# A change to a kernel

A Trainium2 kernel in raw Bass. Each change is traced through the code before it is run; then its result is given, and at the end why.

## The inputs

From the reference program:

~~~python
D_MODEL = 1024
BATCH = 1
SEQ = 256
DEPTH = 1
D_MIX = D_MODEL
D_ATT = D_MIX // 2
ATT_HEAD_DIM = 64
ATT_HEADS = D_ATT // ATT_HEAD_DIM
D_MLSTM = D_MIX - D_ATT
MLSTM_HEADS = 4
MLSTM_HEAD_DIM = D_MLSTM // MLSTM_HEADS
IN_WIDTH = 3 * D_ATT + 4 * D_MLSTM + 2 * MLSTM_HEADS
MOBA_BLOCK = 256
MOBA_TOPK = 3
MOBA_Q_CHUNK = 32
ROPE_THETA = 10000.0
MLSTM_CHUNK = 128
CONV_WIDTH = 4
N_GROUPS = 4
EXPERTS_PER_GROUP = 8
N_EXPERTS = N_GROUPS * EXPERTS_PER_GROUP
TOP_K_EXPERTS = 2
D_EXPERT = 512
MOE_BLOCK_ROWS = 256
NORM_EPS = 1e-6
NEG_INF = -1e30
DEPTH_2 = 2
N_MEM = 256
EPS = 1e-6
SEQ_WIDTH = 2 * D_MODEL
XA_HEADS = 4
XA_HEAD_DIM = D_MODEL // XA_HEADS
XA_WIDTH = XA_HEADS * XA_HEAD_DIM
MIX_WIDTH = SEQ_WIDTH + XA_WIDTH
GLA_HEADS = 4
GLA_DK = (D_MODEL // 2) // GLA_HEADS
GLA_DV = SEQ_WIDTH // GLA_HEADS
GLA_RANK = 16
GLA_TAU = 16.0
GLA_CHUNK = 64
S5_GROUP = 16
S5_GROUPS = SEQ_WIDTH // S5_GROUP
S5_STATE = 64
S5_CHUNK = 128
S5_DT_MIN = 1e-3
S5_DT_MAX = 1e-1
def setup_inputs(seed=0):
    out = dict(first_inputs(seed))
    for name, value in second_inputs(seed + 1).items():
        if name != "x":
            out[name + "_2"] = value
    return out
def setup_inputs(seed=0):
    import zlib
    import numpy as np
    out = dict(_drawn_inputs(seed))
    spreads = {}
    factors = {'norm1_g': 5.428,
     'conv_b': 8.0,
     'attn_out_g': 7.101,
     'mlstm_out_g': 8.0,
     'norm2_g': 3.912,
     'b_rg': 8.0,
     'b_re': 7.808,
     'norm_w_2': 3.109,
     'mem_norm_w_2': 8.0,
     'gla_gate_bias_2': 2.916,
     'gla_out_norm_w_2': 6.811,
     's5_lam_re_2': 200.0,
     's5_b_glu_2': 64.0,
     'final_norm_w_2': 22.489,
     's5_lam_im_2': 25.304,
     's5_log_step_2': 27.68,
     's5_b_re_2': 35.664,
     's5_b_im_2': 35.544,
     's5_c_re_2': 35.08,
     's5_c_im_2': 35.136}
    for name, (base, spread) in spreads.items():
        noise = np.random.default_rng([zlib.crc32(name.encode()), seed]).standard_normal(out[name].shape)
        drawn = base * np.exp(spread * noise) if base else spread * noise
        out[name] = jnp.asarray(drawn.astype(out[name].dtype))
    for name, factor in factors.items():
        out[name] = (out[name] * factor).astype(out[name].dtype)
    return out
~~~

## The kernel

This version passes the check below. Parts that the changes do not touch are left out, as marked.

~~~python
from contextlib import ExitStack
import numpy as np
import concourse.bass as bass
from concourse import mybir
F32 = mybir.dt.float32
F32R = mybir.dt.float32r
BF16 = mybir.dt.bfloat16
I32 = mybir.dt.int32
U32 = mybir.dt.uint32
ALU = mybir.AluOpType
ACT = mybir.ActivationFunctionType
AX = mybir.AxisListType.X
P = 128
# ... lines 14 to 20 left out
RING = 3
TILE = 4096
PI = 3.1415925
TWO_PI = 2.0 * np.pi
# ... lines 25 to 28 left out
FRONT = ("A0", "A2", "A1", "A3", "Q", "K", "V", "U0", "A4", "U1", "A5", "VM", "OM", "A6", "A7", "M0", "A8", "A9",
# ... lines 30 to 32 left out
T_END_FIRST = len(FRONT)
T_GLA = T_END_FIRST + 1
T_GLA_OUT = T_GLA + 14
T_S5 = T_GLA_OUT + 6
# ... lines 37 to 64 left out
class Core:
    def __init__(self, nc, ctx, dram):
        self.nc, self.ctx, self.dram = nc, ctx, dram
        self.ring = self.sb("ring", [P, RING, TILE])
# ... lines 69 to 71 left out
        self.hT = self.sb("hT", [P, KD, TOK])
# ... lines 73 to 79 left out
        self.landed = [self.sem(f"weights_landed_{j}") for j in range(RING)]
        self.tile_done = self.sem("tile_done")
        self.stage_sems = []
    def sb(self, name, shape, dt=F32, ctx=None):
        return (ctx or self.ctx).enter_context(self.nc.sbuf_tensor(name, shape, dt))
    def sem(self, name):
        if self.stage_sems is None:
            return self.ctx.enter_context(self.nc.semaphore(name))
        self.stage_sems.append(self.nc.alloc_semaphore(name))
        return self.stage_sems[-1]
# ... lines 90 to 113 left out
def bc(ap, axis, n):
    ap = ap.unsqueeze(axis)
    shape = list(ap.shape)
    shape[axis] = n
    return ap.broadcast_to(shape)
def stream(k, sp, used_from, used_to):
    n0, n1 = used_from + RING, min(used_to + RING, T_END)
    def load(n, j):
        sp.wait_ge(k.tile_done, n - (RING - 1))
        sp.dma_start(k.ring[:, j, :], k.dram["weights"][n]).then_inc(k.landed[j], 16)
    body = (n1 - n0) // RING
    if body > 1:
        with sp.Fori(0, body) as i:
            for j in range(RING):
                sp.wait_ge(k.tile_done, i * RING + (n0 + j - (RING - 1)))
                sp.dma_start(k.ring[:, (n0 + j) % RING, :],
                             k.dram["weights"][bass.ds(i * RING + (n0 + j), 1)].rearrange("a p n -> (a p) n")
                             ).then_inc(k.landed[(n0 + j) % RING], 16)
        n0 += body * RING
    for n in range(n0, n1):
        load(n, n % RING)
# ... lines 135 to 144 left out
def range_reduce(dve, r, n, ang):
    dve.tensor_scalar(n, ang, 1.0 / TWO_PI, ROUND, ALU.mult, ALU.add)
    dve.drain()
    dve.tensor_scalar(n, n, -ROUND, None, ALU.add)
    dve.drain()
    dve.scalar_tensor_tensor(out=r, in0=n, scalar=-TWO_PI_A, in1=ang, op0=ALU.mult, op1=ALU.add)
    dve.drain()
    dve.scalar_tensor_tensor(out=r, in0=n, scalar=-TWO_PI_B, in1=r, op0=ALU.mult, op1=ALU.add)
    dve.drain()
    dve.scalar_tensor_tensor(out=r, in0=n, scalar=-TWO_PI_C, in1=r, op0=ALU.mult, op1=ALU.add)
    dve.drain()
    return dve.tensor_scalar(r, r, PI, -PI, ALU.min, ALU.max)
def quarter_turn(dve, r, n, angle):
    dve.tensor_scalar(n, angle, PI / 2, -TWO_PI, ALU.is_gt, ALU.mult)
    dve.tensor_scalar(r, angle, float(np.pi / 2), None, ALU.add)
    dve.drain()
    dve.tensor_tensor(r, r, n, ALU.add)
    dve.drain()
    return dve.tensor_scalar(r, r, PI, -PI, ALU.min, ALU.max)
class TwoBanks:
# ... lines 165 to 182 left out
    def full(self, p):
        if self.tile(p) is not None:
            return self.k.tile_done, self.tile(p) + 1
# ... lines 186 to 218 left out
        last = pe.matmul(banks.bank(p)[:, f:f + 1], part[:, f * P:(f + 1) * P], k.c("quarters")[:, 0:1],
                         start=True, stop=True)
# ... lines 221 to 226 left out
def stage_mix(k, a):
    nc, d = k.nc, k.dram
    with ExitStack() as ctx:
        sb = lambda n, s, dt=F32: k.sb(n, s, dt, ctx=ctx)
# ... lines 231 to 245 left out
        ang, red, redc, turns = (r1[:, 1024 + 64 * i:1088 + 64 * i].rearrange("p (t n) -> p t n", t=TT) for i in range(4))
# ... lines 247 to 282 left out
        with nc.Block() as block:
            @block.sync
            def _(sp):
# ... lines 286 to 308 left out
            def _(pe):
# ... lines 310 to 460 left out
            def _(act):
# ... lines 462 to 550 left out
            def _(pool):
                pool.memset(q4[:], 0.0).then_inc(q4_zeroed, 1)
                pool.wait_ge(x_summed, TT)
                rsqrt_mean(k, pool, rstd_x[:], ss_x[:], D).then_inc(x_rstd_ready, 1)
                pool.wait_ge(mem_summed, TT)
                rsqrt_mean(k, pool, rstd_m[:], ss_m[:], D).then_inc(mem_rstd_ready, 1)
                for i, (heads, width) in enumerate(((slice(0, 8), 64), (slice(8, 12), 128))):
                    pool.wait_ge(squares, i + 1)
                    pool.tensor_scalar(hr[:, :, heads], hs[:, :, heads], 1.0 / width, EPS, ALU.mult, ALU.add)
                    pool.drain()
                    for t in range(TT):
                        last = pool.tensor_tensor(out=hr[:, t, heads], in0=hr[:, t, heads],
                                                  in1=k.c("minus_half")[:, heads], op=ALU.pow)
                    last.then_inc(rstd_ready, 1)
            @block.vector
            def _(dve):
# ... lines 567 to 809 left out
def load_expert(k, sp, a, e, j):
    for h in range(2):
        at = slice(h * TILE // 2, (h + 1) * TILE // 2)
        ring = a["ring2"] if e == 0 else k.ring
        sp.dma_start(ring[:, j, at], k.dram["experts"][3 * e + j][:, at]).then_inc(a["expert_landed"][e][j][h], 16)
def stage_route(k, a):
    with ExitStack() as ctx:
        sb = lambda name, s, dt=F32: k.sb(name, s, dt, ctx=ctx)
# ... lines 818 to 836 left out
        with k.nc.Block() as block:
            @block.sync
            def _(sp):
# ... lines 840 to 857 left out
            def _(pe):
# ... lines 859 to 900 left out
            def _(pool):
                pool.memset(a["y"][:], 0.0)
                pool.memset(a["selT"][:], 0.0)
                pool.drain()
                pool.sem_inc(zeroed, 1)
                pool.wait_ge(summed, TT)
                rsqrt_mean(k, pool, rstd[:], ss[:], D).then_inc(rstd_ready, 1)
            @block.scalar
            def _(act):
# ... lines 910 to 932 left out
            def _(dve):
# ... lines 934 to 1020 left out
def stage_experts(k, a):
    S2, HALF = 2 * SLOTS, TILE // 2
    with ExitStack() as ctx:
        sb = lambda name, s, dt=F32: k.sb(name, s, dt, ctx=ctx)
# ... lines 1025 to 1032 left out
        landed, rings = a["expert_landed"], (a["ring2"], k.ring)
# ... lines 1034 to 1042 left out
        with k.nc.Block() as block:
            @block.sync
            def _(sp):
                n_pass = passes(sp)
                def load(b, step, tile):
                    for j in range(3):
                        sp.wait_ge(done, step * 3 + (j + 1 + DONE0))
                        for h in range(2):
                            at = slice(h * HALF, (h + 1) * HALF)
                            sp.dma_start(rings[b][:, j, at], tile(j)[:, at]).then_inc(landed[b][j][h], 16)
# ... lines 1053 to 1065 left out
            def _(pe):
# ... lines 1067 to 1131 left out
            def _(act):
                n_pass = passes(act)
                with act.Fori(0, n_pass) as p:
                    with act.Fori(0, N_EXP // 2) as i:
                        for b in range(2):
                            s = p * N_EXP + i * 2 + b
                            act.wait_ge(done, s * 3 + (2 + DONE0))
                            act.activation(gate[:], h_ps[lower, :], ACT.Silu).then_inc(silu_done, 1)
                            act.wait_ge(selT_done, s + 2)
                            act.copy(selT[:, b, :], selT_ps).then_inc(selT_ready, 1)
                            act.wait_ge(act_turned, s + 1)
                            act.copy(act_t[:], actT_ps).then_inc(act_t_ready, 1)
                            act.wait_ge(done, s * 3 + (3 + DONE0))
                            act.copy(y[:], y_ps).then_inc(y_ready, 1)
            @block.vector
            def _(dve):
# ... lines 1148 to 1176 left out
def stage_first_end(k, a):
    with ExitStack() as ctx:
# ... lines 1179 to 1186 left out
        with k.nc.Block() as block:
            @block.vector
            def _(dve):
# ... lines 1190 to 1209 left out
            def _(act):
                for t in range(TT):
                    for i, (sem, src, junk) in enumerate(((x_ready, k.x, sq), (xg_ready, xg, sq_g))):
                        act.wait_ge(sem, t + 1)
                        act.activation(junk[:, t], src[:, t], ACT.Square, accum_out=ss[:, t, i:i + 1]).then_inc(summed, 1)
                for t in range(TT):
                    act.wait_ge(*((half_done, 1) if t == 0 else (k.tile_done, T_END_FIRST + 1)))
                    act.activation(a["vm"][:, t, 512:1024], k.ps[:, 6 + t, :], ACT.Copy).then_inc(vm_out, 1)
            @block.gpsimd
            def _(pool):
                for t in range(TT):
                    pool.wait_ge(summed, 2 * t + 1)
                    mean, tiny, both, turn_by, keep_by = (stat[:, t, i:i + 1] for i in range(5))
                    pool.tensor_scalar(mean, ss[:, t, 0:1], 1.0 / D, EPS, ALU.mult, ALU.add)
                    pool.drain()
                    pool.tensor_scalar(tiny, mean, EPS, None, ALU.mult)
                    pool.tensor_tensor(out=keep_by, in0=mean, in1=k.c("minus_half")[:, 0:1], op=ALU.pow)
                    pool.wait_ge(summed, 2 * t + 2)
                    pool.tensor_scalar(both, ss[:, t, 1:2], 1.0 / D, None, ALU.mult)
                    pool.drain()
                    pool.tensor_tensor(both, both, tiny, ALU.add)
                    pool.drain()
                    pool.tensor_tensor(out=turn_by, in0=both, in1=k.c("minus_half")[:, 0:1], op=ALU.pow
                                       ).then_inc(rstd_ready, 1)
            @block.tensor
            def _(pe):
                k.wait_tile(pe, T_END_FIRST)
                w = k.slot(T_END_FIRST)
                def memory_half(t, kks):
                    for kk in kks:
                        last = pe.matmul(k.ps[:, 6 + t, :], k.memT[:, kk, t * P:(t + 1) * P], w[:, kk, :],
                                         start=(kk == 0), stop=(kk == KD - 1), skip_group_check=True)
                    return last
                memory_half(0, range(KD)).then_inc(half_done, 1)
                memory_half(1, range(KD // 2))
                for t in range(TT):
                    pe.wait_ge(scaled, t + 1)
                    for f in range(KD):
                        last = pe.transpose(tps[:, t, f // 4, f % 4], xn[:, t, f * P:(f + 1) * P], k.c("ident"))
                        if f % 4 == 3:
                            last.then_inc(turned, 1)
                memory_half(1, range(KD // 2, KD)).then_inc(k.tile_done, 1)
# ... lines 1252 to 1274 left out
class Strassen:
# ... lines 1276 to 1283 left out
    def sum_weights(self, eng, i):
        n = self.first + i
        b11, b12, b21, b22 = self.weights_of(i)
        t1, t2, t4 = self.weight_sums[i % 2]
        eng.wait_ge(self.k.landed[n % RING], 16 * (n // RING + 1))
        if i >= self.fresh:
            eng.wait_ge(self.k.tile_done, n - 1)
# ... lines 1291 to 1295 left out
        eng.tensor_tensor(t4, b21, t2, ALU.subtract).then_inc(self.weights_ready, 1)
    def factors(self, i, rows, row_sums):
# ... lines 1298 to 1300 left out
        t1, t2, t4 = self.weight_sums[i % 2]
# ... lines 1302 to 1312 left out
class GateTiles(Strassen):
    def __init__(self, k, rows, row_sums, weight_sums, ctx):
        super().__init__(k, "glu", T_GLU, weight_sums, 2)
        self.rows, self.row_sums = rows, row_sums
        self.rows_ready, self.bank_done, self.bank_read, self.gate_summed = (
            k.sem(f"glu_{n}") for n in ("rows_ready", "bank_done", "bank_read", "summed"))
# ... lines 1319 to 1326 left out
    def pe_tile(self, pe, i):
# ... lines 1328 to 1332 left out
        for p in self.PRODUCTS:
# ... lines 1334 to 1340 left out
            if p == self.PRODUCTS[-1]:
                last.then_inc(k.tile_done, 1)
# ... lines 1343 to 1362 left out
    def dve_last_bank(self, dve, n):
        c11, c12, _c21, _c22 = self.quarters_of(n)
        dve.wait_ge(self.k.tile_done, self.first + 2 * n + 2)
# ... lines 1366 to 1368 left out
        dve.sem_inc(self.gate_summed, 1)
# ... lines 1370 to 1375 left out
class TokenTiles(Strassen):
    def __init__(self, k, name, first, src, row_sums, weight_sums, quarters, spare):
# ... lines 1378 to 1380 left out
        (self.rows_ready, self.part_done, self.p1_out, self.c11_out, self.u2_out, self.c22_out, self.rest_out) = (
            k.sem(f"{name}_{n}") for n in ("rows_ready", "part_done", "p1_out", "c11_out", "u2_out", "c22_out", "rest_out"))
# ... lines 1383 to 1406 left out
    def pe_second(self, pe, i):
# ... lines 1408 to 1410 left out
        self.pe_products(pe, i, 1, ("p4", "p3"), False).then_inc(self.k.tile_done, 1)
# ... lines 1412 to 1426 left out
    def dve_rest(self, dve, i):
        _c11, c12, c21, _c22 = self.quarters(i)
        dve.wait_ge(self.k.tile_done, self.first + i + 1)
# ... lines 1430 to 1432 left out
class OutProjection(Strassen):
    def __init__(self, k, name, first, zT, bases, row_sums, weight_sums, ctx, fresh=2, sq=None):
# ... lines 1435 to 1437 left out
        self.rows_ready = [k.sem(f"{name}_out_rows_ready_{kb}") for kb in range(3)]
        self.bank_done = k.sem(f"{name}_out_bank_done")
        self.added = k.sem(f"{name}_out_added")
        self.summed = k.sem(f"{name}_out_squared")
# ... lines 1442 to 1445 left out
        self.rstd_ready = k.sem(f"{name}_out_rstd_ready")
# ... lines 1447 to 1459 left out
    def pe_tile(self, pe, i, products=Strassen.PRODUCTS):
# ... lines 1461 to 1466 left out
        for p in products:
# ... lines 1468 to 1472 left out
            if p == self.PRODUCTS[-1]:
                last.then_inc(k.tile_done, 1)
            elif self.ends(i) and p in ("p6", "p7", "p4"):
                last.then_inc(self.bank_done, 1)
    def dve_add(self, dve, n):
        x11, x12, x21, x22 = (self.k.x[:, t, n * 512 + TOK * h:n * 512 + TOK * h + TOK] for t in range(TT) for h in range(2))
        v, add = self.part[:], lambda x, y: dve.tensor_tensor(x, x, y, ALU.add)
# ... lines 1480 to 1498 left out
        dve.wait_ge(self.k.tile_done, self.first + max(i for i in range(6) if self.order[i][0] == n) + 1)
        add(x12, self.sum_of(n, "p3"))
        add(x11, self.sum_of(n, "p2")).then_inc(self.added, 1)
    def act_squares(self, act, n):
        for j, t in enumerate((1, 0)):
            act.wait_ge(self.added, 2 * n + j + 1)
            act.activation(self.sq[:], self.k.x[:, t, n * 512:(n + 1) * 512], ACT.Square,
                           accum_out=self.ss[:, t, n:n + 1]).then_inc(self.summed, 1)
            act.drain()
# ... lines 1508 to 1514 left out
def stage_gla_layer(k, a):
    with ExitStack() as ctx:
        sb = lambda n, s: k.sb(n, s, ctx=ctx)
# ... lines 1518 to 1525 left out
        decay, ss, rstd, junk = sb("decay", [P, 16]), sb("o_ss", [P, 8]), sb("o_rstd", [P, 8]), sb("o_sq", [P, 512])
# ... lines 1527 to 1530 left out
        lr, li, ls, th, red, redc, t1, t2, ar, ai = (sb(f"s5_{x}", [P, 64]) for x in (
# ... lines 1532 to 1537 stand in the diff
        small = pieces(qT[:], P) + pieces(kT[:], P) + pieces(endT[:].rearrange("p h t s -> p (h t) s"), P)
        small += [k.row("gla_bias").rearrange("p (k n) -> p k n", k=4)] + pieces(xqT[:], P)
        large = pieces(state[:], TOK) + pieces(eq[:], TOK) + pieces(qk[:], TOK) + pieces(ek[:], TOK)
        out = OutProjection(k, "gla", T_GLA_OUT, zT, (0, 4), (small[0:3], small[3:6], small[6:9]), (large[0:3], large[3:6]),
# ... lines 1542 to 1545 left out
        tiles = TokenTiles(k, "gla_tm", T_GLA, k.hT, pieces(xqT[:], P),
# ... lines 1547 to 1554 left out
        (low_in, half_done, z_silu, out_dve, out_act, r_done, rT_ready, g_pre, abs_ready, log_ready, g_ready, cum_done, exp_done,
         dec_ready, turned, qkT_ready, att_done, att_ready, upd_done, state_ready, tile_out, o_ready, o_copied, summed,
         rstd_ready, gated, o_turned, z_ready, scored, max_ready, xa_exp_done, p_ready, p_turned, pT_ready,
         xa_out) = (k.sem(n) for n in names)
        lam_in, dt_ready, args_ready, trig_ready, ab_ready, ab_turned, ab_copied, ab_out, s5_scaled, s5_turned = (
            k.sem(x) for x in ("lam_in", "dt_ready", "s5_args_ready", "s5_trig_ready", "s5_ab_ready", "s5_ab_turned",
# ... lines 1561 to 1574 left out
        def wait_half(engine, i):
            if i % 2:
                engine.wait_ge(k.tile_done, T_GLA + i // 2 + 1)
# ... lines 1578 to 1581 left out
        endT_ps = k.ps[:, 4, :].rearrange("p (h t s) -> p h t s", h=4, t=TT)
        cross_ps = k.ps[0:64, 0, :].rearrange("p (i s) -> p i s", i=8)
# ... lines 1584 to 1596 stand in the diff
                    m, h = T_GLA + i // 2, i % 2
                    if h == 0:
# ... lines 1599 to 1604 left out
                    if i < 2:
                        for kk in range(KD):
                            last = pe.matmul(bank, k.hT[:, kk, h * P:(h + 1) * P], w[:, kk, :],
# ... lines 1608 to 1613 left out
                    last.then_inc(k.tile_done if h else half_done, 1)
# ... lines 1615 to 1726 left out
                last.then_inc(xa_out, 1)
# ... lines 1728 to 1732 left out
                pe.wait_ge(ab_ready, 1)
                pe.wait_ge(out.added, 2)
                pe.transpose(k.ps[:, 0, 0:P], ab[:].rearrange("p c n -> p (c n)"), k.c("ident")).then_inc(ab_turned, 1)
# ... lines 1736 to 1744 left out
            def _(act):
# ... lines 1746 to 1763 left out
                act.activation(decay[:], k.ps[:, 0, 0:16], ACT.Exp).then_inc(exp_done, 1)
# ... lines 1765 to 1776 left out
                for i in range(6, TM_END):
                    silu(i)
                    if i < 8:
# ... lines 1780 to 1785 stand in the diff
                for i in range(8):
# ... lines 1787 to 1799 stand in the diff
                act.dma_start(k.dram["s5_ab_rows"].rearrange("c n p -> (c n) p"), ab_T[:]).then_inc(ab_out, 16)
                out.act_squares(act, 1)
            @block.gpsimd
            def _(pool):
                for i in range(1, TM_END):
# ... lines 1805 to 1810 stand in the diff
                def take(i):
# ... lines 1812 to 1820 left out
                dve.tensor_tensor(g, two(0), bc(k.row("gla_bias"), 1, TT), ALU.add)
# ... lines 1822 to 1888 left out
                dve.wait_ge(rstd_ready, 1)
# ... lines 1890 to 1895 stand in the diff
                    dve.wait_ge(z_silu, m + 1)
                    last = dve.tensor_tensor(o, o, z_tm[m], ALU.mult)
# ... lines 1898 to 1903 stand in the diff
                    dve.drain()
# ... lines 1905 to 1912 left out
                dve.reciprocal(rs[:], rs[:])
# ... lines 1914 to 1920 left out
                dve.wait_ge(xa_out, 1)
                z = zT[:, 16:24, :]
                dve.tensor_tensor(z, z, fm(hi), ALU.mult).then_inc(z_ready, 1)
# ... lines 1924 to 1971 stand in the diff
                out.dve_add(dve, 1)
                for j, t in enumerate((1, 0)):
# ... lines 1974 to 1976 left out
                for j, t in enumerate((1, 0)):
                    for b in range(2):
                        dve.wait_ge(s5_turned, 2 * j + b + 1)
                        dve.tensor_tensor(k.hT[:, 4 * b:4 * b + 4, t * P:(t + 1) * P], hT_ps[:, t, b],
                                          bc(gain[:, 4 * b:4 * b + 4], 2, P), ALU.mult)
def stage_s5_scan(k, a):
    with ExitStack() as ctx:
        sb = lambda name, s: k.sb(name, s, ctx=ctx)
# ... lines 1985 to 1999 stand in the diff
        u_of = lambda q: a["uT"][:, q, :].rearrange("p (c e) -> p e c", e=2)
        vr, vi = (k.ps[:, 0:4, c * S:(c + 1) * S] for c in range(2))
# ... lines 2002 to 2009 left out
        with k.nc.Block() as block:
            @block.sync
            def _(sp):
                def load_b(q):
                    sp.dma_start(b_fm[:, q % 2], k.dram["s5_b"][q]).then_inc(b_in[q % 2], 16)
                    for j in range(4):
# ... lines 2016 to 2022 stand in the diff
                    sp.wait_ge(k.tile_done, T_S5 + m - (RING - 1))
                    sp.dma_start(k.ring[:, (T_S5 + m) % RING, :], k.dram["weights"][T_S5 + m]
                                 ).then_inc(k.landed[(T_S5 + m) % RING], 16)
# ... lines 2026 to 2028 left out
                sp.dma_start(own[:], k.dram["pair_diag"]).then_inc(own_in, 16)
# ... lines 2030 to 2032 left out
                load_tile(RING)
                for q in range(N):
# ... lines 2035 to 2063 stand in the diff
                    m, h = T_S5 + i // 2, i % 2
                    if h == 0:
# ... lines 2066 to 2073 left out
                    if i < 28:
                        rhs = k.hT if i < 24 else k.memT
# ... lines 2076 to 2079 left out
                    last.then_inc(k.tile_done if h else half_done, 1)
                def bu(q):
                    pe.wait_ge(b_in[q % 2], 80 * (q // 2 + 1))
                    pe.wait_ge(ab_ready, q + 1)
                    pe.wait_ge(half_out, q // 2 + 1)
                    if q:
                        pe.wait_ge(bu_used, q)
                    for c in range(2):
                        for e, w in enumerate((ab, b_fm[:, q % 2])):
                            for j in range(4):
                                rows = slice(32 * j, 32 * j + 32)
                                last = pe.matmul(k.ps[:, j, c * S:(c + 1) * S], w[rows, c, :], u_of(q)[rows, e, :],
# ... lines 2092 to 2104 stand in the diff
                    pe.wait_ge(skip_ready, q + 1)
# ... lines 2106 to 2115 stand in the diff
                half(1)
                bu(0)
# ... lines 2118 to 2129 stand in the diff
                    b = q % 2
                    if q >= 2:
                        act.wait_ge(table_used, q - 1)
                    for j in range(4):
                        act.activation(sin[b][:, j, :], even, ACT.Copy, scale=a["turns"][:, 4 * q + j:4 * q + j + 1],
                                       bias=ROUND)
                    act.drain()
                    act.activation(sin[b][:], sin[b][:], ACT.Copy, bias=-ROUND).then_inc(n_ready, 1)
                def tables(q):
                    b = q % 2
                    act.wait_ge(frac_ready, q + 1)
                    act.activation(cos[b][:], sin[b][:], ACT.Abs)
                    act.drain()
                    act.activation(sin[b][:], sin[b][:], ACT.Sin, scale=6.2831845)
                    act.activation(cos[b][:], cos[b][:], ACT.Sin, scale=-6.2831845,
                                   bias=a["half_pi"][:]).then_inc(turn_ready, 1)
                def take(i):
                    act.wait_ge(k.tile_done if i % 2 else half_done, T_S5 + i // 2 + 1 if i % 2 else i // 2 + 1)
# ... lines 2148 to 2164 left out
            def _(dve):
                def fraction(q):
                    b = q % 2
                    dve.wait_ge(n_ready, q + 1)
                    for j in range(4):
                        last = dve.scalar_tensor_tensor(out=sin[b][:, j, :], in0=even,
                                                        scalar=a["turns"][:, 4 * q + j:4 * q + j + 1], in1=sin[b][:, j, :],
                                                        op0=ALU.mult, op1=ALU.subtract)
                    last.then_inc(frac_ready, 1)
                def step_in(q):
                    dve.wait_ge(b_in[q % 2], 80 * (q // 2 + 1))
                    b = b_fm[:, q % 2]
                    for c in range(2):
                        dve.tensor_tensor(t_ab[:, c], b, bc(a_fm[:, q % 2, c, :], 1, 2), ALU.mult)
                    dve.drain()
                    dve.tensor_tensor(ab[:, 0, :], t_ab[:, 0, 0, :], t_ab[:, 1, 1, :], ALU.subtract)
                    dve.tensor_tensor(ab[:, 1, :], t_ab[:, 0, 1, :], t_ab[:, 1, 0, :], ALU.add).then_inc(ab_ready, 1)
                def take_y(q):
                    dve.wait_ge(y_done, q + 1)
                    u, out = (x.rearrange("p e c -> p c e") for x in (
# ... lines 2185 to 2198 stand in the diff
                    dve.tensor_tensor(z_im[:], vi, cos[b][:], ALU.mult)
                    dve.tensor_tensor(t_re[:], vi, sin[b][:], ALU.mult)
                    dve.tensor_tensor(t_im[:], vr, sin[b][:], ALU.mult).then_inc(bu_used, 1)
                    if q < N - 1:
# ... lines 2203 to 2206 left out
                    dve.tensor_tensor(z_im[:], z_im[:], t_im[:], ALU.subtract)
                    dve.drain()
                    for j in range(4):
                        d = a["decay"][:, 4 * q + j:4 * q + j + 1].broadcast_to([P, S])
# ... lines 2211 to 2218 stand in the diff
                    dve.tensor_tensor(t_im[:], z_re[:], sin[b][:], ALU.mult)
                    dve.drain()
                    dve.sem_inc(table_used, 1)
# ... lines 2222 to 2227 stand in the diff
def stage_s5_out(k, a, out_dram):
    with ExitStack() as ctx:
        sb = lambda name, s: k.sb(name, s, ctx=ctx)
        sig, p, pT = sb("glu_sig", [P, 2, 4, TOK]), sb("xa1_p", [P, 8, TOK]), sb("xa1_pT", [P, 4, 2, TOK])
        mx, rs = sb("xa1_mx", [P, 8]), sb("xa1_rs", [P, 8])
        rows, rows_in = k.hold_rows(("final_norm",), ctx), k.sem("final_row_in")
        names = ("xa1_scored", "xa1_max_ready", "xa1_exp_done", "xa1_p_ready", "xa1_turned", "xa1_pT_ready", "xa1_out_done",
                 "y_gelu", "z_silu", "sig_ready", "z_ready", "xa1_z_ready", "sig_used", "stored", "normed", "gate_turned")
        (scored, max_ready, exp_done, p_ready, turned, pT_ready, out_done, y_gelu, z_silu, sig_ready, z_ready,
         xa_z_ready, sig_used, stored, normed, gate_turned) = (k.sem(n) for n in names)
# ... lines 2238 to 2251 left out
        with k.nc.Block() as block:
            @block.sync
            def _(sp):
                sp.dma_start(*rows).then_inc(rows_in, 16)
                stream(k, sp, T_GLU, T_END)
                for j, t in enumerate((1, 0)):
                    sp.wait_ge(normed, j + 1)
                    sp.dma_start(out_dram.rearrange("a (t p) d -> p (a t) d", p=P)[:, t, :], k.x[:, t, :]
                                 ).then_inc(stored, 16)
                sp.wait_ge(stored, 16 * TT)
            @block.tensor
            def _(pe):
# ... lines 2264 to 2307 left out
            def _(act):
# ... lines 2309 to 2328 left out
            def _(dve):
# ... lines 2330 to 2357 left out
                def gate(n):
# ... lines 2359 to 2362 left out
                    dve.sem_inc(sig_used, 1)
# ... lines 2364 to 2394 left out
            def _(pool):
                out.pool_rstd(pool)
# ... lines 2397 to 2401 left out
        a["coef"] = k.sb("s5_coef", [P, 4, 16, 2, 4], ctx=ctx)
# ... lines 2403 to 2443 left out
def s5_arrays(g):
# ... lines 2445 to 2448 left out
    b_by_state = np.zeros((16, 2, 64, 2, 4, 2, 16), np.float32)
# ... lines 2450 to 2464 left out
def kernel(**inputs):
# ... lines 2466 to 2491 left out
    weights = np.concatenate(groups, axis=0)
# ... lines 2493 to 2513 left out
    arrays = {
        "weights": weights, "experts": experts, "cols": cols, "rows": rows, **constants(),
# ... lines 2516 to 2523 left out
    fed, dram = {}, {}
# ... lines 2525 to 2530 stand in the diff
    return run_bass_kernel_spmd(nc, [fed], core_ids=[0]).results[0]["out_0"]
~~~

## The check

Each version is built for the chip and then run in the instruction-level simulator with its race detector on. The run must end, and the outputs must be finite and agree with the reference within bounds. A version can fail by a data race, a semaphore race, a deadlock, NaN or inf, wrong values, a read of memory that it has not written, or a refusal by the build. The simulator fills memory that was never written with NaN and refuses most reads of bytes that still belong to an earlier tile.

## Change 1, to the kernel above

~~~diff
--- before.py
+++ after.py
@@ -1532,6 +1532,11 @@
             "lam_re", "lam_im", "log_step", "th", "red", "redc", "t1", "t2", "ar", "ai"))
         ab, ab_T = sb("s5_ab", [P, 2, 64]), sb("s5_ab_rows_sb", [P, P])
         xn, zT = v[:, :, 0:1024], a["zT"]
+        c_bar, c_tmp = sb("c_bar_out", [P, 2, 2, 2, 4, 32]), sb("c_tmp", [P, 2, 2, 4, 32])
+        c_raw = [x.rearrange("p (q j c g) -> p q j c g", q=y, j=4, c=2) for x, y in (
+            (k.hT[:].rearrange("p f t -> p (f t)"), 8), (v[:, 0, 1024:2048], 4), (v[:, 1, 1024:2048], 4))]
+        raw_of = lambda q: c_raw[0][:, q] if q < 8 else c_raw[q // 4 - 1][:, q % 4]
+        c_in, c_ready, c_out, coef_ready = (k.sem(f"s5_c_{x}") for x in ("in", "ready", "out", "coef_ready"))
         flat = lambda x: x.rearrange("p a n -> p (a n)")
         pieces = lambda x, n: [flat(x)[:, i * 4 * n:(i + 1) * 4 * n].rearrange("p (k n) -> p k n", k=4)
                                for i in range(flat(x).shape[1] // (4 * n))]
@@ -1584,13 +1589,25 @@
         with k.nc.Block() as block:
             @block.sync
             def _(sp):
+                def load(n):
+                    sp.wait_ge(k.tile_done, n - (RING - 1))
+                    sp.dma_start(k.ring[:, n % RING, :], k.dram["weights"][n]).then_inc(k.landed[n % RING], 16)
                 sp.dma_start(w_rank[:], k.dram["w_rank"]).then_inc(low_in, 16)
                 sp.dma_start(w_up[:], k.dram["w_up"]).then_inc(low_in, 16)
                 sp.dma_start(*rows).then_inc(low_in, 16)
                 for dst, name in ((lr, "lam_re_s"), (li, "lam_im_s"), (ls, "log_step_s")):
                     sp.dma_start(dst[:], k.dram[name]).then_inc(lam_in, 16)
-                stream(k, sp, T_END_FIRST, T_S5)
+                stream(k, sp, T_END_FIRST, T_GLA_OUT)
+                for h, q in ((0, 0), (1, 8), (2, 12)):
+                    n = 8 if h == 0 else 4
+                    if h == 1:
+                        load(T_GLA_OUT + RING)
+                        sp.wait_ge(xa_out, 1)
+                    sp.dma_start(c_raw[h], k.dram["s5_c"][q:q + n].rearrange("q p j c g -> p q j c g")).then_inc(c_in, 16)
+                for n in range(T_GLA_OUT + RING + 1, T_S5 + RING):
+                    load(n)
                 sp.wait_ge(ab_out, 16)
+                sp.wait_ge(c_out, 16 * 16)
             @block.tensor
             def _(pe):
                 def half(i):
@@ -1780,6 +1797,12 @@
                         tiles.act_c11(act, i + 2)
                     if i == 6:
                         tiles.act_p1(act, 9)
+                act.wait_ge(lam_in, 48)
+                act.activation(ls[:], ls[:], ACT.Exp).then_inc(dt_ready, 1)
+                act.wait_ge(args_ready, 1)
+                act.activation(a["decay"][:], a["decay"][:], ACT.Exp)
+                act.activation(ai[:], red[:], ACT.Sin)
+                act.activation(ar[:], redc[:], ACT.Sin).then_inc(trig_ready, 1)
                 for i in range(FM, HALVES):
                     take(i)
                 act.wait_ge(max_ready, 1)
@@ -1787,13 +1810,11 @@
                     last = act.activation(p[:, i, :], s_ps[:, i, :], ACT.Exp, bias=mx[:, i:i + 1], scale=1.0 / 16.0,
                                           accum_out=rs[:, i:i + 1])
                 last.then_inc(xa_exp_done, 1)
-                act.wait_ge(lam_in, 48)
-                act.activation(ls[:], ls[:], ACT.Exp).then_inc(dt_ready, 1)
-                act.wait_ge(args_ready, 1)
-                act.activation(a["decay"][:], a["decay"][:], ACT.Exp)
-                act.activation(ai[:], red[:], ACT.Sin)
-                act.activation(ar[:], redc[:], ACT.Sin).then_inc(trig_ready, 1)
-                out.act_squares(act, 0)
+                for q in range(16):
+                    if q == 10:
+                        out.act_squares(act, 0)
+                    act.wait_ge(c_ready, q + 1)
+                    act.dma_start(k.dram["s5_c_bar"][q], c_bar[:, q % 2].rearrange("p c e j g -> p (c e j g)")).then_inc(c_out, 16)
                 act.wait_ge(ab_turned, 1)
                 act.activation(ab_T[:], k.ps[:, 0, 0:P], ACT.Copy).then_inc(ab_copied, 1)
                 act.wait_ge(ab_copied, 1)
@@ -1805,6 +1826,21 @@
                     tiles.sum_weights(pool, i)
                 pool.wait_ge(summed, 8)
                 rsqrt_mean(k, pool, rstd[:], ss[:], 512).then_inc(rstd_ready, 1)
+                pool.wait_ge(coef_ready, 1)
+                for q in range(16):
+                    pool.wait_ge(c_in, 16 if q < 8 else 48)
+                    b = q % 2
+                    if q >= 2:
+                        pool.wait_ge(c_out, 16 * (q - 1))
+                    c_re, c_im = (bc(raw_of(q)[:, :, c, :], 1, 2) for c in range(2))
+                    cr, neg_cr, neg_ci = (bc(a["coef"][:, i, q], 3, 32) for i in (0, 2, 3))
+                    pool.tensor_tensor(c_bar[:, b, 0], c_re, cr, ALU.mult)
+                    pool.tensor_tensor(c_bar[:, b, 1], c_re, neg_ci, ALU.mult)
+                    pool.tensor_tensor(c_tmp[:, 0], c_im, neg_ci, ALU.mult)
+                    pool.tensor_tensor(c_tmp[:, 1], c_im, neg_cr, ALU.mult)
+                    pool.drain()
+                    pool.tensor_tensor(c_bar[:, b], c_bar[:, b], c_tmp[:], ALU.add).then_inc(c_ready, 1)
+                    pool.drain()
                 out.pool_rstd(pool)
             @block.vector
             def _(dve):
@@ -1890,6 +1926,14 @@
                 normalise(0)
                 tiles.dve_rest(dve, 9)
                 normalise(1)
+                dve.wait_ge(dt_ready, 1)
+                dve.tensor_tensor(a["decay"][:], lr[:], ls[:], ALU.mult)
+                dve.tensor_tensor(th[:], li[:], ls[:], ALU.mult)
+                dve.drain()
+                range_reduce(dve, red[:], t1[:], th[:])
+                dve.drain()
+                dve.tensor_scalar(a["turns"][:], red[:], 1.0 / TWO_PI, None, ALU.mult)
+                quarter_turn(dve, redc[:], t1[:], red[:]).then_inc(args_ready, 1)
                 dve.drain()
                 for m in range(4):
                     o = v[:, :, m * 512:(m + 1) * 512]
@@ -1898,6 +1942,40 @@
                     if m % 2:
                         last.then_inc(gated, 1)
                 dve.drain()
+                dve.wait_ge(trig_ready, 1)
+                dve.tensor_tensor(ab[:, 0, :], ar[:], a["decay"][:], ALU.mult)
+                dve.tensor_tensor(ab[:, 1, :], ai[:], a["decay"][:], ALU.mult)
+                dve.tensor_tensor(t1[:], lr[:], lr[:], ALU.mult)
+                dve.tensor_tensor(t2[:], li[:], li[:], ALU.mult)
+                dve.drain()
+                dve.sem_inc(ab_ready, 1)
+                dve.tensor_tensor(a["decay"][:], a["decay"][:], a["decay"][:], ALU.mult)
+                dve.tensor_scalar(ar[:], ab[:, 0, :], -1.0, None, ALU.add)
+                dve.tensor_tensor(t1[:], t1[:], t2[:], ALU.add)
+                dve.drain()
+                dve.reciprocal(t1[:], t1[:])
+                dve.tensor_tensor(th[:], ar[:], lr[:], ALU.mult)
+                dve.tensor_tensor(red[:], ab[:, 1, :], li[:], ALU.mult)
+                dve.tensor_tensor(redc[:], ab[:, 1, :], lr[:], ALU.mult)
+                dve.tensor_tensor(t2[:], ar[:], li[:], ALU.mult)
+                dve.drain()
+                dve.tensor_tensor(th[:], th[:], red[:], ALU.add)
+                dve.tensor_tensor(redc[:], redc[:], t2[:], ALU.subtract)
+                dve.drain()
+                pairs = lambda x: x.rearrange("p (q j) -> p q j", j=4)
+                coef_re, coef_im = a["coef"][:, 0], a["coef"][:, 1]
+                dve.tensor_tensor(coef_re[:, :, 0, :], pairs(th[:]), pairs(t1[:]), ALU.mult)
+                dve.tensor_tensor(coef_im[:, :, 0, :], pairs(redc[:]), pairs(t1[:]), ALU.mult)
+                dve.drain()
+                dve.tensor_tensor(pairs(th[:]), coef_re[:, :, 0, :], pairs(ab[:, 0, :]), ALU.mult)
+                dve.tensor_tensor(pairs(t2[:]), coef_im[:, :, 0, :], pairs(ab[:, 1, :]), ALU.mult)
+                dve.tensor_tensor(pairs(red[:]), coef_re[:, :, 0, :], pairs(ab[:, 1, :]), ALU.mult)
+                dve.tensor_tensor(pairs(redc[:]), coef_im[:, :, 0, :], pairs(ab[:, 0, :]), ALU.mult)
+                dve.drain()
+                dve.tensor_tensor(coef_re[:, :, 1, :], pairs(th[:]), pairs(t2[:]), ALU.subtract)
+                dve.tensor_tensor(coef_im[:, :, 1, :], pairs(red[:]), pairs(redc[:]), ALU.add)
+                dve.drain()
+                dve.tensor_scalar(a["coef"][:, 2:4], a["coef"][:, 0:2], -1.0, None, ALU.mult).then_inc(coef_ready, 1)
                 for r in range(2):
                     dve.wait_ge(o_turned, KD * (r + 1))
                     dve.tensor_copy(zT[:, 8 * r:8 * r + 8, :], fm(lo)).then_inc(z_ready, 1)
@@ -1924,48 +2002,6 @@
                 dve.drain()
                 out.dve_rows(dve, 2)
                 out.sum_weights(dve, 3)
-                dve.wait_ge(dt_ready, 1)
-                dve.tensor_tensor(a["decay"][:], lr[:], ls[:], ALU.mult)
-                dve.tensor_tensor(th[:], li[:], ls[:], ALU.mult)
-                dve.drain()
-                range_reduce(dve, red[:], t1[:], th[:])
-                dve.drain()
-                dve.tensor_scalar(a["turns"][:], red[:], 1.0 / TWO_PI, None, ALU.mult)
-                quarter_turn(dve, redc[:], t1[:], red[:]).then_inc(args_ready, 1)
-                dve.wait_ge(trig_ready, 1)
-                dve.tensor_tensor(ab[:, 0, :], ar[:], a["decay"][:], ALU.mult)
-                dve.tensor_tensor(ab[:, 1, :], ai[:], a["decay"][:], ALU.mult)
-                dve.tensor_tensor(t1[:], lr[:], lr[:], ALU.mult)
-                dve.tensor_tensor(t2[:], li[:], li[:], ALU.mult)
-                dve.drain()
-                dve.sem_inc(ab_ready, 1)
-                dve.tensor_tensor(a["decay"][:], a["decay"][:], a["decay"][:], ALU.mult)
-                dve.tensor_scalar(ar[:], ab[:, 0, :], -1.0, None, ALU.add)
-                dve.tensor_tensor(t1[:], t1[:], t2[:], ALU.add)
-                dve.drain()
-                dve.reciprocal(t1[:], t1[:])
-                dve.tensor_tensor(th[:], ar[:], lr[:], ALU.mult)
-                dve.tensor_tensor(red[:], ab[:, 1, :], li[:], ALU.mult)
-                dve.tensor_tensor(redc[:], ab[:, 1, :], lr[:], ALU.mult)
-                dve.tensor_tensor(t2[:], ar[:], li[:], ALU.mult)
-                dve.drain()
-                dve.tensor_tensor(th[:], th[:], red[:], ALU.add)
-                dve.tensor_tensor(redc[:], redc[:], t2[:], ALU.subtract)
-                dve.drain()
-                pairs = lambda x: x.rearrange("p (q j) -> p q j", j=4)
-                coef_re, coef_im = a["coef"][:, 0], a["coef"][:, 1]
-                dve.tensor_tensor(coef_re[:, :, 0, :], pairs(th[:]), pairs(t1[:]), ALU.mult)
-                dve.tensor_tensor(coef_im[:, :, 0, :], pairs(redc[:]), pairs(t1[:]), ALU.mult)
-                dve.drain()
-                dve.tensor_tensor(pairs(th[:]), coef_re[:, :, 0, :], pairs(ab[:, 0, :]), ALU.mult)
-                dve.tensor_tensor(pairs(t2[:]), coef_im[:, :, 0, :], pairs(ab[:, 1, :]), ALU.mult)
-                dve.tensor_tensor(pairs(red[:]), coef_re[:, :, 0, :], pairs(ab[:, 1, :]), ALU.mult)
-                dve.tensor_tensor(pairs(redc[:]), coef_im[:, :, 0, :], pairs(ab[:, 0, :]), ALU.mult)
-                dve.drain()
-                dve.tensor_tensor(coef_re[:, :, 1, :], pairs(th[:]), pairs(t2[:]), ALU.subtract)
-                dve.tensor_tensor(coef_im[:, :, 1, :], pairs(red[:]), pairs(redc[:]), ALU.add)
-                dve.drain()
-                dve.tensor_scalar(a["coef"][:, 2:4], a["coef"][:, 0:2], -1.0, None, ALU.mult)
                 out.dve_add(dve, 0)
                 out.sum_weights(dve, 4)
                 out.sum_weights(dve, 5)
@@ -1985,15 +2021,16 @@
         S = TOK // 2
         b_fm, b_sm, a_fm = sb("b_raw", [P, 2, 2, P]), sb("b_by_state", [P, 2, 2, P]), sb("s5_a_rows", [P, 2, 2, P])
         ab, t_ab = sb("ab_bar", [P, 2, P]), sb("ab_tmp", [P, 2, 2, P])
-        craw, cb, ct = sb("c_raw", [P, 2, 4, 2, 32]), sb("c_bar", [P, 2, 2, 2, 4, 32]), sb("c_tmp", [P, 2, 2, 4, 32])
+        cb = sb("c_bar", [P, 3, 2, 2, 4, 32])
         skip, own = sb("skip", [P, P]), sb("pair_diag", [P, P])
         sin, cos = ([sb(f"s5_{x}{i}", [P, 4, S]) for i in range(2)] for x in ("sin", "cos"))
         z_re, z_im, t_re, t_im = (sb(f"s5_{x}", [P, 4, S]) for x in ("z_re", "z_im", "t_re", "t_im"))
-        x_re, x_im = (sb(f"s5_{x}", [P, 4, S + 1]) for x in ("x_re", "x_im"))
-        b_in, c_in, bs_in = ([k.sem(f"s5_{x}_in_{i}") for i in range(2)] for x in ("b", "c", "b_by_state"))
-        names = ("own_in", "c_bar_ready", "ab_bar_ready", "bu_done", "bu_used", "n_ready", "frac_ready", "turn_ready",
+        x_re, x_im = (sb(f"s5_{x}", [P, 2, 4, S + 1]) for x in ("x_re", "x_im"))
+        b_in, bs_in = ([k.sem(f"s5_{x}_in_{i}") for i in range(2)] for x in ("b", "b_by_state"))
+        cb_in = [k.sem(f"s5_c_bar_in_{i}") for i in range(3)]
+        names = ("own_in", "ab_bar_ready", "bu_done", "bu_used", "n_ready", "frac_ready", "turn_ready",
                  "table_used", "rotated", "skip_done", "skip_ready", "y_done", "y_out", "first_half_done", "half_out")
-        (own_in, cb_ready, ab_ready, bu_done, bu_used, n_ready, frac_ready, turn_ready, table_used, rotated, skip_done,
+        (own_in, ab_ready, bu_done, bu_used, n_ready, frac_ready, turn_ready, table_used, rotated, skip_done,
          skip_ready, y_done, y_out, half_done, half_out) = (k.sem(f"s5_{x}") for x in names)
         N = 16
         even = k.c("iota256").rearrange("p (c e) -> p e c", e=2)[:, 0, :]
@@ -2016,7 +2053,7 @@
                         sp.dma_start(a_fm[32 * j:32 * j + 32, q % 2], k.dram["s5_ab_rows"][:, 4 * q + j, :]
                                      .partition_broadcast(32)).then_inc(b_in[q % 2], 16)
                 def load_c(q):
-                    sp.dma_start(craw[:, q % 2], k.dram["s5_c"][q]).then_inc(c_in[q % 2], 16)
+                    sp.dma_start(cb[:, q % 3].rearrange("p c e j g -> p (c e j g)"), k.dram["s5_c_bar"][q]).then_inc(cb_in[q % 3], 16)
                 def load_bs(q):
                     sp.dma_start(b_sm[:, q % 2], k.dram["s5_b_by_state"][q]).then_inc(bs_in[q % 2], 16)
                 def load_tile(m):
@@ -2035,29 +2072,14 @@
                     if q + 2 < N:
                         sp.wait_ge(bu_done, q + 1)
                         load_b(q + 2)
-                        sp.wait_ge(cb_ready, q + 1)
+                        if q:
+                            sp.wait_ge(y_done, q)
                         load_c(q + 2)
                         sp.wait_ge(skip_done, q + 1)
                         load_bs(q + 2)
                     for i in halves_of[q]:
                         if i % 2:
                             load_tile(i // 2 + RING)
-            @block.gpsimd
-            def _(pool):
-                for q in range(N):
-                    b = q % 2
-                    pool.wait_ge(c_in[b], 16 * (q // 2 + 1))
-                    if q >= 2:
-                        pool.wait_ge(y_done, q - 1)
-                    c_re, c_im = (bc(craw[:, b, :, c, :], 1, 2) for c in range(2))
-                    cr, neg_cr, neg_ci = (bc(a["coef"][:, i, q], 3, 32) for i in (0, 2, 3))
-                    pool.tensor_tensor(cb[:, b, 0], c_re, cr, ALU.mult)
-                    pool.tensor_tensor(cb[:, b, 1], c_re, neg_ci, ALU.mult)
-                    pool.tensor_tensor(ct[:, 0], c_im, neg_ci, ALU.mult)
-                    pool.tensor_tensor(ct[:, 1], c_im, neg_cr, ALU.mult)
-                    pool.drain()
-                    pool.tensor_tensor(cb[:, b], cb[:, b], ct[:], ALU.add).then_inc(cb_ready, 1)
-                    pool.drain()
             @block.tensor
             def _(pe):
                 def half(i):
@@ -2092,13 +2114,13 @@
                                                  start=(e == 0), stop=(e == 1), skip_group_check=True)
                     last.then_inc(bu_done, 1)
                 def skip_product(q):
-                    pe.wait_ge(cb_ready, q + 1)
+                    pe.wait_ge(cb_in[q % 3], 16 * (q // 3 + 1))
                     pe.wait_ge(bs_in[q % 2], 16 * (q // 2 + 1))
                     if q >= 2:
                         pe.wait_ge(y_out, q - 1)
                     for c in range(2):
                         last = pe.matmul(k.ps[:, 4 + q % 2, 2 * S:3 * S], b_sm[:, q % 2, c, :],
-                                         cb[:, q % 2, c, 0].rearrange("p j g -> p (j g)"), start=(c == 0), stop=(c == 1),
+                                         cb[:, q % 3, c, 0].rearrange("p j g -> p (j g)"), start=(c == 0), stop=(c == 1),
                                          skip_group_check=True)
                     last.then_inc(skip_done, 1)
                 def y(q):
@@ -2106,10 +2128,10 @@
                     pe.wait_ge(rotated, q + 1)
                     out = k.ps[:, 4 + q % 2, :]
                     pe.matmul(out[:, 0:S], skip[:], u_of(q)[:, 0, :], start=True, stop=False, skip_group_check=True)
-                    for c, x in enumerate((x_re, x_im)):
+                    for c, x in enumerate((x_re[:, q % 2], x_im[:, q % 2])):
                         for e in range(2):
                             for j in range(4):
-                                last = pe.matmul(out[32 * j:32 * j + 32, e * S:(e + 1) * S], cb[:, q % 2, c, 1 - e, j, :],
+                                last = pe.matmul(out[32 * j:32 * j + 32, e * S:(e + 1) * S], cb[:, q % 3, c, 1 - e, j, :],
                                                  x[:, j, e:e + S], start=False, stop=(c == 1), skip_group_check=True)
                     last.then_inc(y_done, 1)
                 half(0)
@@ -2118,12 +2140,14 @@
                 for q in range(N):
                     now = halves_of[q]
                     half(now[0])
+                    if q:
+                        y(q - 1)
                     if q < N - 1:
                         bu(q + 1)
                     skip_product(q)
                     for i in now[1:]:
                         half(i)
-                    y(q)
+                y(N - 1)
             @block.scalar
             def _(act):
                 def numbers(q):
@@ -2185,14 +2209,14 @@
                         u_of(q), k.ps[:, 4 + q % 2, 0:TOK].rearrange("p (e c) -> p e c", e=2)))
                     dve.scalar_tensor_tensor(out=u, in0=u, in1=out, scalar=k.col("s5_d", q),
                                              op0=ALU.mult, op1=ALU.add).then_inc(y_out, 1)
-                dve.memset(x_re[:, :, 0:1], 0.0)
-                dve.memset(x_im[:, :, 0:1], 0.0)
+                dve.memset(x_re[:, :, :, 0:1], 0.0)
+                dve.memset(x_im[:, :, :, 0:1], 0.0)
                 fraction(0)
                 step_in(0)
                 dve.wait_ge(own_in, 16)
                 for q in range(N):
                     b = q % 2
-                    e_re, e_im = x_re[:, :, 1:], x_im[:, :, 1:]
+                    e_re, e_im = x_re[:, b, :, 1:], x_im[:, b, :, 1:]
                     dve.wait_ge(turn_ready, q + 1)
                     dve.wait_ge(bu_done, q + 1)
                     dve.tensor_tensor(z_re[:], vr, cos[b][:], ALU.mult)
@@ -2211,8 +2235,6 @@
                         dve.tensor_tensor_scan(z_re[:, j, :], d, z_re[:, j, :], 0.0, ALU.mult, ALU.add)
                         dve.tensor_tensor_scan(z_im[:, j, :], d, z_im[:, j, :], 0.0, ALU.mult, ALU.add)
                     dve.drain()
-                    if q:
-                        take_y(q - 1)
                     dve.tensor_tensor(e_re, z_re[:], cos[b][:], ALU.mult)
                     dve.tensor_tensor(e_im, z_im[:], cos[b][:], ALU.mult)
                     dve.tensor_tensor(t_re[:], z_im[:], sin[b][:], ALU.mult)
@@ -2222,6 +2244,8 @@
                     dve.tensor_tensor(e_re, e_re, t_re[:], ALU.subtract)
                     dve.tensor_tensor(e_im, e_im, t_im[:], ALU.add).then_inc(rotated, 1)
                     dve.wait_ge(skip_done, q + 1)
+                    if q:
+                        take_y(q - 1)
                     dve.tensor_tensor(skip[:], k.ps[:, 4 + b, 2 * S:3 * S], own[:], ALU.mult).then_inc(skip_ready, 1)
                     dve.drain()
                 take_y(N - 1)
@@ -2525,6 +2549,7 @@
     for name, value in arrays.items():
         fed[f"in_{name}"] = np.ascontiguousarray(value)
         dram[name] = nc.dram_tensor(f"in_{name}", value.shape, mybir.dt.from_np(value.dtype), kind="ExternalInput").ap()
+    dram["s5_c_bar"] = nc.dram_tensor("s5_c_bar", (16, P, 512), F32).ap()
     dram["s5_ab_rows"] = nc.dram_tensor("s5_ab_rows", (2, 64, P), F32).ap()
     out = nc.dram_tensor("out_0", (1, TOK, D), F32, kind="ExternalOutput").ap()
     build(nc, dram, out)
~~~

### Trace

1. The hunks, in order.
 - GLA buffers: adds `c_bar` (two slots), `c_tmp`, `c_raw` views over `k.hT` and `v[:, t, 1024:2048]`, and semaphores `c_in`, `c_ready`, `c_out`, `coef_ready`.
 - GLA sync: the stream stops at `T_GLA_OUT`; adds three raw-C loads, explicit loads of the remaining tiles, and a final wait on `c_out`.
 - GLA scalar: the S5 exponent and sines move before the FM takes; adds 16 stores of `c_bar`.
 - GLA gpsimd: adds 16 products before `out.pool_rstd`.
 - GLA vector: moves the S5 coefficient arithmetic up and adds a `coef_ready` increment.
 - S5 buffers: drops raw C and its temporary, makes `cb` three slots and `x_re`, `x_im` two slots, and adds `cb_in[3]`.
 - S5 sync and gpsimd: `load_c` reads `s5_c_bar`; the gpsimd block goes.
 - S5 tensor: `y(q-1)` moves into trip q; slots change.
 - S5 vector: `take_y(q-1)` moves behind the `skip_done` wait.
 - Host: adds DRAM `s5_c_bar`, (16, 128, 512).

2. Shapes. `k.hT` holds 8 x 256 = 2048 floats per partition, which is 8 x 4 x 2 x 32. Each half row of `v` holds 1024 = 4 x 256. `raw_of(8)` picks index 1, entry 0; `raw_of(12)` picks index 2, entry 0; `raw_of(15)` picks index 2, entry 3. `bc(raw_of(q)[:, :, c, :], 1, 2)` is [P,2,4,32], as is `bc(a["coef"][:, i, q], 3, 32)`. Every gpsimd operand is in SBUF. The store moves 2 x 2 x 4 x 32 = 512 floats into a (P, 512) row. These close.

3. May the raw C overwrite `k.hT` while projections still read it? The last streamed tile is T_GLA_OUT+2, and its load waits for `tile_done >= T_GLA_OUT`, the end of the 14 GLA tiles. The Trainium skill says matmuls complete in program order, so the projection reads have finished. The late write of `k.hT` by the vector engine waits on `s5_turned`, which follows the normalisation that needs `out.pool_rstd`. That call stands behind all 16 gpsimd trips and their closing drain. For `v`, the second load waits `xa_out >= 1`; the transposes' position on the tensor queue is left out, so this is closed only as far as printed.

4. Does moving the S5 arithmetic make a cycle? Scalar runs the TM loop, then `act.wait_ge(lam_in, 48)`, Exp, and `dt_ready`. Vector reaches `dt_ready` after `normalise(1)` and then raises `args_ready` without waiting on the tensor engine. Scalar raises `trig_ready`, then goes on to the FM takes. Vector meets `trig_ready` after the gated products, so nothing in the printed chain points back. `coef_ready` comes from the last product, behind drains. The squares for output half 0 sit at trip 10 and need `c_ready` 9 and 10, hence `c_in` 48, hence `xa_out`; scalar's exponentials for that are already issued. The order of output tiles against `xa_out` on the tensor engine is left out.

5. The `c_bar` slots, by hand.
 - q=0: slot 0, no `c_out` wait, `c_ready` becomes 1. Scalar passes `act.wait_ge(c_ready, q + 1)` and issues store 0.
 - q=1: slot 1, no `c_out` wait, `c_ready` becomes 2. Scalar issues store 1 without waiting for store 0.
 - q=2: slot 0 is about to be overwritten; the guard is `pool.wait_ge(c_out, 16 * (q - 1))`, that is 16.

 Can anything but store 0 bring `c_out` to 16? Both stores use `.then_inc(c_out, 16)`, and both may be in flight, since `c_ready` is already 2. The Trainium skill states that a DMA's 16 increments come separately from engines that finish independently, and that two DMAs in flight on one semaphore can fill each other's count. It also says completion is not FIFO per issuing engine. So 16 can be made up partly of store 1's increments while store 0 still reads slot 0.

6. Is there another order between store 0's completion and trip 2? Scalar's next wait is on `c_ready`, not on `c_out`. The gpsimd drain covers gpsimd's own instructions, not a DMA on the scalar queue. Sync waits on `c_out` only at 256. Nothing else printed waits for store 0. A middle trip, q=7, waits for 96 while stores 5 and 6 may both be in flight: the same shape. At q=15 the wait is 224 with store 14 possibly in flight. At q=10 the `out.act_squares` call only delays issue of store 10 and adds no completion wait. The suspicion stands. The final `sp.wait_ge(c_out, 16 * 16)` is sound, because 256 needs all sixteen stores.

7. `c_in` has three loads. `pool.wait_ge(c_in, 16 if q < 8 else 48)`: 48 is the full total, hence sound. For q < 8, can 16 be met by loads 1 or 2? Sync issues load 0, then `load(T_GLA_OUT + RING)` and `sp.wait_ge(xa_out, 1)`, then loads 1 and 2. None of these waits is on `c_in`. Gpsimd first waits for `coef_ready`, which also does not depend on load 0. In practice load 0 has long landed, but no printed line orders that before load 1's increments. This is a second instance of the same fault.

8. The new code's other semaphores. `cb_in[q % 3]` has one semaphore per slot, with the wait `16 * (q // 3 + 1)`. `load_c(q+2)` fills slot (q-1)%3 after `sp.wait_ge(y_done, q)`, which means y(q-1) has read it. That reader waited for the same slot's earlier load, so one load per semaphore is in flight. For q=0, slot 2 is unused. The contrast shows what `c_out` lacks.

9. S5 order. In trip q the tensor engine runs the half, y(q-1), bu(q+1), skip_product(q). y(q-1) needs `skip_ready` q and `rotated` q, both from vector trip q-1. bu(q+1) needs `bu_used` q+1 and `ab_ready` q+2, issued early in vector trip q. skip_product(q) needs `y_out` q-1, from take_y(q-2) in trip q-1. Vector then waits `skip_done` q+1 and calls take_y(q-1), which waits `y_done` q. No cycle appears, and the last `y(N - 1)` meets the last `take_y(N - 1)`.

10. Slots and banks. `skip` is rewritten only after `y_done` q, so y(q-1) has read it. `x_re[:, b]` at q is free because trip q-1 waited for y(q-2). Skip product q uses bank 4+q%2 while take_y(q-1) reads the other; the next product there waits on `y_out`. The `memset` now zeroes column 0 of both slots. These close.

11. Space. GLA gains 4096 + 2048 bytes per partition; S5 gains 2048 + 4128 - 4096 = 2080 bytes. The totals cannot be formed from the printed lines.

12. Weighing. The arithmetic, the S5 double buffers and the printed wait chains hold. The wait on `c_out` at 16*(q-1) with two stores of that semaphore in flight can be met by different increments, and the `c_in` wait at 16 has the same form. The `c_in` wait is met first, at q=0; the `c_out` wait follows at q=2. A detector of such waits should report it before any value goes wrong; the slot overwrite behind it would count as a data race only second. The forecast is a semaphore race. The residual chance of passing is that the detector takes the DMAs of one queue as ordered.

Verdict before the run: it fails with a semaphore race (chance of passing: 24 in 100).

### Result

The version failed with a semaphore race.

~~~text
SemaphoreRace: Pool (I-3481) waits for semaphore $106 s5_c_out >= 16, which can be met by Activation (I-3339) (incremented it to 16) and also by Activation (I-3341) (incremented it to 32): on hardware the wait may pass after either.
~~~

## Trying a fix

Steps 5 and 6 already found this fault: stores 0 and 1 both raise `s5_c_out`, to 16 and 32, while Pool waits for 16. One semaphore per `c_bar` slot supplies the missing order. Step 7's `c_in` wait has the same slip, so load 0 gets its own.

~~~diff
--- before.py
+++ after.py
@@ -1537,5 +1537,6 @@
             (k.hT[:].rearrange("p f t -> p (f t)"), 8), (v[:, 0, 1024:2048], 4), (v[:, 1, 1024:2048], 4))]
         raw_of = lambda q: c_raw[0][:, q] if q < 8 else c_raw[q // 4 - 1][:, q % 4]
-        c_in, c_ready, c_out, coef_ready = (k.sem(f"s5_c_{x}") for x in ("in", "ready", "out", "coef_ready"))
+        c_ready, coef_ready = (k.sem(f"s5_c_{x}") for x in ("ready", "coef_ready"))
+        c_in, c_out = ([k.sem(f"s5_c_{x}_{i}") for i in range(2)] for x in ("in", "out"))
         flat = lambda x: x.rearrange("p a n -> p (a n)")
         pieces = lambda x, n: [flat(x)[:, i * 4 * n:(i + 1) * 4 * n].rearrange("p (k n) -> p k n", k=4)
@@ -1604,9 +1605,11 @@
                         load(T_GLA_OUT + RING)
                         sp.wait_ge(xa_out, 1)
-                    sp.dma_start(c_raw[h], k.dram["s5_c"][q:q + n].rearrange("q p j c g -> p q j c g")).then_inc(c_in, 16)
+                    sp.dma_start(c_raw[h], k.dram["s5_c"][q:q + n].rearrange("q p j c g -> p q j c g")
+                                 ).then_inc(c_in[min(h, 1)], 16)
                 for n in range(T_GLA_OUT + RING + 1, T_S5 + RING):
                     load(n)
                 sp.wait_ge(ab_out, 16)
-                sp.wait_ge(c_out, 16 * 16)
+                for b in range(2):
+                    sp.wait_ge(c_out[b], 16 * 8)
             @block.tensor
             def _(pe):
@@ -1815,5 +1818,6 @@
                         out.act_squares(act, 0)
                     act.wait_ge(c_ready, q + 1)
-                    act.dma_start(k.dram["s5_c_bar"][q], c_bar[:, q % 2].rearrange("p c e j g -> p (c e j g)")).then_inc(c_out, 16)
+                    act.dma_start(k.dram["s5_c_bar"][q], c_bar[:, q % 2].rearrange("p c e j g -> p (c e j g)")
+                                  ).then_inc(c_out[q % 2], 16)
                 act.wait_ge(ab_turned, 1)
                 act.activation(ab_T[:], k.ps[:, 0, 0:P], ACT.Copy).then_inc(ab_copied, 1)
@@ -1829,8 +1833,8 @@
                 pool.wait_ge(coef_ready, 1)
                 for q in range(16):
-                    pool.wait_ge(c_in, 16 if q < 8 else 48)
+                    pool.wait_ge(c_in[q // 8], 16 if q < 8 else 32)
                     b = q % 2
                     if q >= 2:
-                        pool.wait_ge(c_out, 16 * (q - 1))
+                        pool.wait_ge(c_out[b], 16 * (q // 2))
                     c_re, c_im = (bc(raw_of(q)[:, :, c, :], 1, 2) for c in range(2))
                     cr, neg_cr, neg_ci = (bc(a["coef"][:, i, q], 3, 32) for i in (0, 2, 3))
~~~

Store q raises only its slot's semaphore and is issued behind `c_ready` q+1, which Pool raises after waiting for store q-2; so each count has one source. `c_in[0]` gets one load, `c_in[1]` two with a wait for their full 32, and sync waits for 128 on each slot. Two semaphores more are needed. The larger risk is a hidden fault: raw C over `v`, or `xa_out` against the output tiles, rests on left-out lines. Passing looks likelier than not. Chance of passing: 80 in 100.

The patched version passed the check.

The run confirms the split of `c_out` by slot in the simulator; the patched version was not run on a chip. It cures the fault: trip q waits for store q-2 alone, store q-1 may still be in flight, and nothing of the change is given up. The patch also mends `c_in`, but no run tested that hunk alone, so it is not proven. The printed lines show no other place to mend.

## Why change 1 failed

The deciding rule comes from the Trainium skill's DMA page: a DMA's engines finish independently, and two DMAs in flight on one semaphore can fill each other's count. Before the change, `cb` fed the tensor engine directly and its slots were guarded by `y_done`, a count raised by matmuls, which complete in order. On a chip store 0 may still be reading slot 0 when the products overwrite it, so wrong coefficients could reach `s5_c_bar`; this harm was not run.

The trace in hindsight. The forecast was right. Steps 5 and 6 decided it, and they hold. The recounts hold: 96 at q=7, 224 at q=15, and 2080 bytes in S5. Step 12 ranked `c_in` first by gpsimd's program order; the message names `s5_c_out`, so it confirms that fault alone. Step 7's "long landed" is a guess, and steps 3 and 4 rested partly on left-out tensor lines. The pass of the patched version supports the moved arithmetic and the S5 reordering in the simulator.

To carry over. When a change lets several DMAs increment one semaphore, check for each wait that every increment it does not count is ordered after the wait, or after the increments that it counts. If one is ordered after neither, the count does not show which DMA finished.
